# A change to a kernel

A Trainium2 kernel in raw Bass for eight cores. Each change is traced through the code before it is run; then its result is given, and at the end why.

## The inputs

From the reference program:

~~~python
D_MODEL = 1024
BATCH = 8
SEQ = 8192
DEPTH = 1
DEC_BATCH = 32
DEC_SEQ = 2048
PAST_LEN = 128
MIX_WIDTH = D_MODEL
W_A = MIX_WIDTH // 2
W_B = MIX_WIDTH - W_A
HEAD_DIM = 64
N_HEADS_A = W_A // HEAD_DIM
N_HEADS_B = W_B // HEAD_DIM
CONV_A = 3
CONV_B = 31
RMS_EPS = 1e-6
LN_EPS = 1e-5
IN_COLS = 4 * W_A + 3 * W_B
SPLITS = (W_A, 2 * W_A, 3 * W_A, 4 * W_A, 4 * W_A + W_B, 4 * W_A + 2 * W_B)
kernel_name = "hybrid_gated_conv_conformer_encoder"
def setup_inputs(seed: int = 0) -> dict:
    key = jax.random.key(seed)
    ks = jax.random.split(key, 16)
    f32 = jnp.float32
    D = D_MODEL
    x_prompt = jax.random.normal(ks[0], (BATCH, SEQ, D), f32)
    x_sample = jax.random.normal(ks[1], (DEC_BATCH, DEC_SEQ, D), f32)
    c_prompt = jax.random.normal(ks[2], (BATCH, D), f32)
    c_sample = jax.random.normal(ks[3], (DEC_BATCH, D), f32)
    norm_g = 1.0 + 0.02 * jax.random.normal(ks[4], (DEPTH, D), f32)
    w_ada = jax.random.normal(ks[5], (DEPTH, D, 3 * D), f32) * (D ** -0.5)
    b_ada = 0.02 * jax.random.normal(ks[6], (DEPTH, 3 * D), f32)
    w_in = jax.random.normal(ks[7], (DEPTH, D, IN_COLS), f32) * (D ** -0.5)
    conv_a_w = jax.random.normal(ks[8], (DEPTH, CONV_A, W_A), f32) * (CONV_A ** -0.5)
    conv_b_w = jax.random.normal(ks[9], (DEPTH, CONV_B, W_B), f32) * (CONV_B ** -0.5)
    conv_b_b = 0.02 * jax.random.normal(ks[10], (DEPTH, W_B), f32)
    ln_g = 1.0 + 0.02 * jax.random.normal(ks[11], (DEPTH, W_B), f32)
    ln_b = 0.02 * jax.random.normal(ks[12], (DEPTH, W_B), f32)
    w_out = jax.random.normal(ks[13], (DEPTH, MIX_WIDTH, D), f32) * (MIX_WIDTH ** -0.5)
    final_g = 1.0 + 0.02 * jax.random.normal(ks[14], (D,), f32)
    return {"x_prompt": x_prompt, "x_sample": x_sample, "c_prompt": c_prompt, "c_sample": c_sample,
            "norm_g": norm_g, "w_ada": w_ada, "b_ada": b_ada, "w_in": w_in,
            "conv_a_w": conv_a_w, "conv_b_w": conv_b_w, "conv_b_b": conv_b_b,
            "ln_g": ln_g, "ln_b": ln_b, "w_out": w_out, "final_g": final_g}
~~~

## The kernel

This version passes the check below. Parts that the changes do not touch are left out, as marked.

~~~python
import contextlib
import numpy as np
import concourse.bass as bass
import concourse.mybir as mybir
from concourse.bass_utils import run_bass_kernel_spmd
F32 = mybir.dt.float32
BF16 = mybir.dt.bfloat16
AF = mybir.ActivationFunctionType
ALU = mybir.AluOpType
D = 1024
NT = 512
# ... lines 12 to 26 stand in the diff
    tile_seq, tile_first, tile_last = [], [], []
    for s, cnt in enumerate(seq_tiles):
# ... lines 29 to 33 left out
    x_d = nc.dram_tensor("x", [n * NT, D], F32, kind="ExternalInput").ap()
    cT_d = nc.dram_tensor("cT", [D, nseq], F32, kind="ExternalInput").ap()
    ng_d = nc.dram_tensor("ngT", [128, 8], F32, kind="ExternalInput").ap()
    wada_d = nc.dram_tensor("w_ada", [D, 3 * D], F32, kind="ExternalInput").ap()
# ... lines 38 to 49 stand in the diff
    gate_d = nc.dram_tensor("gate_scratch", [nseq, D], F32).ap()
    with contextlib.ExitStack() as st:
        def sb(name, shape, dt):
            return st.enter_context(nc.sbuf_tensor(name, shape, dt))
        def ps(name, shape, dt):
            return st.enter_context(nc.psum_tensor(name, shape, dt))
        def sem(name):
# ... lines 57 to 63 stand in the diff
        gsT = sb("gsT", [128, 8, nseq], F32)
        shT = sb("shT", [128, 8, nseq], F32)
        fg_bc = sb("fg_bc", [128, D], F32)
        hraw = sb("hraw", [128, 8, NT], BF16)
        xs = [sb("xs%d" % i, [128, D], BF16) for i in range(2)]
# ... lines 69 to 82 stand in the diff
        CB0, RB0 = pb[4:8], pb[0:4]
# ... lines 84 to 104 stand in the diff
        rsA = vec[:, 58:62]
        ssE = vec[:, 62:70]
        msE = vec[:, 70:78]
# ... lines 108 to 123 left out
        hTv = hT[:].rearrange("p k n -> p (k n)").bitcast(F32)
        xtv = xt[:].rearrange("p k n -> p (k n)").bitcast(F32)
        x4 = xt[:].rearrange("p k n -> p (k n)").rearrange("p (q n) -> p q n", q=4)
        xblk = xt[:].rearrange("p (k a) n -> p k a n", a=4)
# ... lines 128 to 140 stand in the diff
        s_sa, s_ms, s_ra, s_xs = sem("a_square"), sem("a_ms"), sem("a_rs"), sem("xs_made")
        s_xt, s_hr = sem("blocks_turned"), sem("hraw_moved")
        s_tp, s_hT = sem("pe_transposed"), sem("hT_made")
# ... lines 144 to 155 stand in the diff
                order += [("a", 0, q) for q in range(4)] + [("a", 1, q) for q in range(4) if n > 1]
            elif i < n - 1:
# ... lines 158 to 162 left out
        for m, (kind, i, q) in enumerate(order):
# ... lines 164 to 180 left out
        def tensor_program(pe):
# ... lines 182 to 186 left out
            def transposes(kc, bank, half=0):
                pt = bank[:].bitcast(BF16)[:, half * NT:half * NT + NT]
# ... lines 189 to 191 left out
            def block0(name, banks, done):
                blk = mm_blocks[name]
# ... lines 194 to 209 left out
            def out_group(d, g):
                bank = out_bank(d, g)
                sub, h = g // 2, g % 2
                for kc in range(8):
                    if g == 0 and kc < 4:
                        pe.wait_ge(s_ca, 4 * d + kc + 1)
                    elif g == 0:
                        pe.wait_ge(s_yb, 4 * d + kc - 3)
# ... lines 218 to 233 stand in the diff
                pe.matmul(CB[j][:], lhsT=Bn[:], rhs=zq[j], start=False, stop=True, skip_group_check=True).then_inc(s_ct, 1)
            def var(c, j):
# ... lines 236 to 252 stand in the diff
                    pe.wait_ge(s_gs, 1)
                if kc == 7:
                    pe.wait_ge(s_cbs, 1)
# ... lines 256 to 273 left out
            for i in range(1, n + 2):
                cur, c, d = i < n, i - 1, i - 2
                if cur:
# ... lines 277 to 316 left out
                    for j in range(4):
# ... lines 318 to 324 left out
                        else:
# ... lines 326 to 334 stand in the diff
                        pe.wait_ge(s_sz, 4 * i + 4)
# ... lines 336 to 389 left out
        def scalar_program(act):
            def a_square(i, q):
                b, k = slot_of[("a", i, q)]
                act.wait_ge(s_xl[b], 16 * (k + 1))
# ... lines 394 to 400 stand in the diff
                    act.wait_ge(s_sa, 4 * i)
                act.activation(out=sq_junk[q % 2], in_=xb[b][:], func=AF.Square, accum_out=ssA[:, q:q + 1]).then_inc(s_sa, 1)
            def ln_out(c, j):
                act.wait_ge(s_nm, 4 * c + (3, 4, 3, 4)[j])
                if c == 0 and j == 0:
# ... lines 406 to 413 stand in the diff
                    src = (hTv, xtv)[q // 2][:, (q % 2) * D:(q % 2 + 1) * D]
                else:
                    src = xb[slot_of[("d", d, q)][0]][:]
# ... lines 417 to 421 left out
            def z_copy(c, j):
# ... lines 423 to 429 left out
                elif j == 2:
                    act.wait_ge(s_gst, 64)
                    act.wait_ge(s_wcd, 2)
                    act.wait_ge(s_wcp, 2)
# ... lines 434 to 446 stand in the diff
                act.activation(out=TR[j % 2][:], in_=vbank[:], func=AF.Ln, bias=LN_EPS, scale=1.0).then_inc(s_ln, 1)
                act.wait_ge(s_ln, 4 * c + j + 1)
                act.activation(out=TR[j % 2][:], in_=TR[j % 2][:], func=AF.Exp, scale=-0.5).then_inc(s_rs, 1)
            def pre_table(func, col):
                act.activation(out=dmy[:, col:col + 1], in_=ones[:, 0:1], func=func)
            act.wait_ge(s_ld["cT"], 16)
            act.activation(out=thc, in_=cT_sb, func=AF.Tanh, scale=0.5).then_inc(s_th0, 1)
# ... lines 454 to 456 left out
            for i in range(n + 2):
                cur, c, d = i < n, i - 1, i - 2
# ... lines 459 to 520 left out
        def vector_program(dve):
            def ms_a(i):
                dve.wait_ge(s_sa, 4 * i + 4)
# ... lines 524 to 557 stand in the diff
                    if c == 0:
# ... lines 559 to 576 stand in the diff
                return xb[slot_of[("d", d, q)][0]][:]
            def add(d, g):
# ... lines 579 to 614 left out
            def modulate_bank(i, kc, bank, half=0):
                s = tile_seq[i]
                dve.wait_ge(s_tp, kc + 1 if i == 0 else 8 * i + 2 * (kc // 2) + 2)
                dve.tensor_scalar(out=hT[:, kc, :], in0=bank[:].bitcast(BF16)[:, half * NT:half * NT + NT], scalar1=gsT[:, kc, s:s + 1], scalar2=shT[:, kc, s:s + 1],
                                  op0=ALU.mult, op1=ALU.add).then_inc(s_hT, 1)
            dve.wait_ge(s_th0, 1)
            dve.scalar_tensor_tensor(out=thc, in0=thc, scalar=1.0, in1=cT_sb, op0=ALU.add, op1=ALU.mult).then_inc(s_sct0, 1)
# ... lines 622 to 627 stand in the diff
            dve.wait_ge(s_modt, 1)
            dve.wait_ge(s_ld["badaT"], 16)
            btv = CB0[1][:].rearrange("p (c t h s) -> p t h c s", c=4, t=2, h=2)
            for h in range(2):
                dve.tensor_tensor(out=shT[:, 4 * h:4 * h + 4, :], in0=btv[:, 0, h, :, 0:nseq],
                                  in1=badaT[:, 0, 4 * h:4 * h + 4].unsqueeze(2).to_broadcast([128, 4, nseq]), op=ALU.add)
                dve.scalar_tensor_tensor(out=gsT[:, 4 * h:4 * h + 4, :], in0=btv[:, 1, h, :, 0:nseq], scalar=1.0,
                                         in1=badaT[:, 1, 4 * h:4 * h + 4].unsqueeze(2).to_broadcast([128, 4, nseq]),
                                         op0=ALU.add, op1=ALU.add).then_inc(s_gs0, 1)
            dve.wait_ge(s_gs0, 2)
# ... lines 638 to 644 stand in the diff
            for i in range(n + 2):
                cur, c, d = i < n, i - 1, i - 2
                for j in range(4):
                    if cur:
# ... lines 649 to 659 stand in the diff
                            fin_scale(d - 1, 2)
                        elif j == 1:
                            fin_ms(d - 1, 3)
                        elif j == 2:
                            fin_scale(d - 1, 3)
# ... lines 665 to 681 stand in the diff
                        dve.wait_ge(s_ai, 4 * i + j + 1)
                        if j == 0 and i == 1:
                            dve.wait_ge(s_wcp, 2)
# ... lines 685 to 696 stand in the diff
                        for g in range(4):
                            dve.tensor_tensor(out=gsb[32 * g:32 * g + nseq, 0:256], in0=RB[0][32 * g:32 * g + nseq, 0:256],
                                              in1=bgate[32 * g:32 * g + nseq, :], op=ALU.add).then_inc(s_gg, 1)
# ... lines 700 to 774 left out
        def gpsimd_program(pool):
            made = [0]
            def const(op):
                made[0] += 1
                op.then_inc(s_const, 1)
            def again():
                pool.wait_ge(s_const, made[0])
            def mk_ident(t):
# ... lines 783 to 798 stand in the diff
                                   in_=win_d[k2 * 256:(k2 + 1) * 256, blk * NT:(blk + 1) * NT].rearrange("(k p) n -> p k n", p=128)).then_inc(s_wi[blk][k2], 16)
            def rs_a(i):
# ... lines 801 to 809 left out
                for q in range(4):
# ... lines 811 to 815 left out
                    if q == 2 and i - 2 in folds:
# ... lines 817 to 825 stand in the diff
                pool.tensor_tensor(out=rsE[:, e:e + 1], in0=msE[:, e:e + 1], in1=mhalf[:, 0:1], op=ALU.pow).then_inc(s_re, 1)
            def product(i, kc):
                pool.wait_ge(s_fl[kc], 16 * (fold_no[i] + 1))
                pool.tensor_tensor(out=w_out_sb[:, kc, :], in0=stage_of(kc, i), in1=gate_bc, op=ALU.mult).then_inc(s_wo, 1)
# ... lines 830 to 842 stand in the diff
            const(pool.memset(mhalf, -0.5))
            again()
# ... lines 845 to 849 left out
            for i in range(n + 2):
                cur, c, d = i < n, i - 1, i - 2
# ... lines 852 to 865 left out
                    product(i - 1, 6)
# ... lines 867 to 875 stand in the diff
                    product(i - 1, 7)
# ... lines 877 to 885 left out
        def sync_program(sp):
            def small(t, dram, key):
                sp.dma_start(out=t, in_=dram).then_inc(s_ld[key], 16)
            def x_load(kind, i, q):
# ... lines 890 to 907 stand in the diff
                if i >= 3:
                    sp.wait_ge(s_hT, 8 * i)
                sp.wait_ge(s_xt, 4 * (i - 1))
                for r in range(4):
                    for a in range(4):
# ... lines 913 to 924 stand in the diff
                buf = wst[m % 4]
                if m < 8:
                    sp.dma_start(out=buf, in_=wada_d[m * 128:(m + 1) * 128, 0:2 * D]).then_inc(s_wa[m % 4], 16)
                else:
                    sp.dma_start(out=buf.rearrange("p (k n) -> p k n", k=2),
                                 in_=wada_d[(m - 8) * 256:(m - 7) * 256, 2 * D:3 * D].rearrange("(k p) n -> p k n", p=128)).then_inc(s_wa[m % 4], 16)
            def fold_load(i, kc):
                sp.dma_start(out=stage_of(kc, i), in_=wout_d[kc * 128:(kc + 1) * 128, :]).then_inc(s_fl[kc], 16)
# ... lines 933 to 935 left out
            for q in range(4):
# ... lines 937 to 946 stand in the diff
                w_ada_load(m)
            for i in range(n + 2):
                cur, c, d = i < n, i - 1, i - 2
# ... lines 950 to 955 stand in the diff
                    x_load("a", i + 1, 3)
                if i - 1 in folds:
                    if d - 1 >= 0:
                        sp.wait_ge(s_dd, 8 * d)
                    fold_load(i - 1, 5)
# ... lines 961 to 968 stand in the diff
                    sp.wait_ge(s_wi[2][3], 16)
# ... lines 970 to 972 left out
                    sp.wait_ge(s_wi[3][3], 16)
# ... lines 974 to 987 left out
                if i == n:
                    sp.wait_ge(s_mb, 4 * n)
# ... lines 990 to 996 stand in the diff
                    if i + 1 < n:
                        sp.wait_ge(s_hT, 8 * (i + 2))
                    sp.dma_start(out=gate_bc, in_=gate_d[folds[i]:folds[i] + 1, :].partition_broadcast(128)).then_inc(s_gl, 16)
                    sp.wait_ge(s_cv, 4 * i)
                    for kc in range(5):
# ... lines 1002 to 1007 stand in the diff
            y_store(n - 1, 2)
            y_store(n - 1, 3)
            for b in range(XBN):
                cnt = sum(1 for m, k in enumerate(order) if k[0] == "d" and m % XBN == b)
                if cnt:
                    sp.wait_ge(s_yst[b], 16 * cnt)
# ... lines 1014 to 1032 left out
def _core_inputs(k, x_prompt, x_sample, c_prompt, c_sample, shared):
    xs4 = x_sample[4 * k:4 * k + 4].reshape(-1, D)
    x = np.concatenate([x_prompt[k], xs4], axis=0)
    cT = np.ascontiguousarray(np.concatenate([c_prompt[k][None], c_sample[4 * k:4 * k + 4]], axis=0).T)
    m = {"x": np.ascontiguousarray(x, dtype=np.float32), "cT": cT.astype(np.float32)}
# ... lines 1038 to 1050 stand in the diff
        "ngT": f(np.asarray(norm_g)[0].reshape(8, 128).T),
# ... lines 1052 to 1064 stand in the diff
def kernel(x_prompt, x_sample, c_prompt, c_sample, norm_g, w_ada, b_ada, w_in,
           conv_a_w, conv_b_w, conv_b_b, ln_g, ln_b, w_out, final_g):
    x_prompt = np.asarray(x_prompt, dtype=np.float32)
# ... lines 1068 to 1081 left out
~~~

## The check

Each version is built for the chip and then run in the instruction-level simulator with its race detector on. The run must end, and the outputs must be finite and agree with the reference within bounds. A version can fail by a data race, a semaphore race, a deadlock, NaN or inf, wrong values, a read of memory that it has not written, or a refusal by the build. The simulator fills memory that was never written with NaN and refuses most reads of bytes that still belong to an earlier tile.

## Change 1, to the kernel above

~~~diff
--- before.py
+++ after.py
@@ -12,15 +12,16 @@
 INC = 3584
 KB = 31
 KA = 3
-NQ = 8
-UW = NT + 32
-XW = NT + 4 * (NQ - 1)
+NQ = 4
+NH = NT // 2
+HW = 8
+XW = NH + 4 * (NQ - 1)
 RMS_EPS = 1e-6
 LN_EPS = 1e-5
 N_CORES = 8
 SEQ_TILES = (16, 4, 4, 4, 4)
 XBN = 5
-N_CONST = 23
+N_CONST = 13
 def build_nc(seq_tiles=SEQ_TILES):
     nseq = len(seq_tiles)
     n = sum(seq_tiles)
@@ -38,12 +39,11 @@
     bada_d = nc.dram_tensor("b_ada", [1, 3 * D], F32, kind="ExternalInput").ap()
     badaT_d = nc.dram_tensor("badaT", [128, 16], F32, kind="ExternalInput").ap()
     win_d = nc.dram_tensor("w_in", [D, INC], F32, kind="ExternalInput").ap()
-    cbk_d = nc.dram_tensor("cbk", [128, 12], F32, kind="ExternalInput").ap()
     ca_d = nc.dram_tensor("caT", [128, 4 * KA], F32, kind="ExternalInput").ap()
-    wsel_d = nc.dram_tensor("wsel", [128, 4 * 4 * NQ], F32, kind="ExternalInput").ap()
-    cbb_d = nc.dram_tensor("cbbT", [128, 4], F32, kind="ExternalInput").ap()
-    lng_d = nc.dram_tensor("lngT", [128, 4], F32, kind="ExternalInput").ap()
-    lnb_d = nc.dram_tensor("lnbT", [128, 4], F32, kind="ExternalInput").ap()
+    wsel_d = nc.dram_tensor("wsel", [128, 4 * 8 * NQ * 2], F32, kind="ExternalInput").ap()
+    cbb_d = nc.dram_tensor("cbbT", [128, 8], F32, kind="ExternalInput").ap()
+    lng_d = nc.dram_tensor("lngT", [128, 8], F32, kind="ExternalInput").ap()
+    lnb_d = nc.dram_tensor("lnbT", [128, 8], F32, kind="ExternalInput").ap()
     wout_d = nc.dram_tensor("w_out", [D, D], F32, kind="ExternalInput").ap()
     fg_d = nc.dram_tensor("fg", [1, D], F32, kind="ExternalInput").ap()
     y_d = nc.dram_tensor("y", [n * NT, D], F32, kind="ExternalOutput").ap()
@@ -57,7 +57,7 @@
             return st.enter_context(nc.semaphore(name))
         w_in_sb = sb("w_in_sb", [128, 8, INC], BF16)
         w_out_sb = sb("w_out_sb", [128, 8, D], BF16)
-        WC = sb("WC", [128, 4, 4, NQ, 32], BF16)
+        WC = sb("WC", [128, 4, 8, NQ, 32], BF16)
         Bm = sb("Bm", [128, 128], BF16)
         Bn = sb("Bn", [128, 128], BF16)
         ident = sb("ident", [128, 128], BF16)
@@ -69,14 +69,15 @@
         xt = sb("xt", [128, 32, 128], BF16)
         hT = sb("hT", [128, 8, NT], BF16)
         yT = [sb("yT%d" % i, [128, 8, NT], BF16) for i in range(3)]
-        u_sb = [sb("u%d" % i, [128, 4, UW], BF16) for i in range(2)]
-        X = sb("X", [128, 4, 4, XW], BF16)
+        u_sb = [sb("u%d" % i, [128, 4, 2, NH + 2 * HW], BF16) for i in range(2)]
+        X = sb("X", [128, 8, 4, XW], BF16)
         t1_sb = [sb("t1%d" % i, [128, 4, NT + 2], BF16) for i in range(2)]
         sqb = [sb("sq%d" % i, [128, NT], BF16) for i in range(3)]
         xb = [sb("xb%d" % i, [128, D], F32) for i in range(XBN)]
         TA = [sb("TA%d" % i, [128, NT], F32) for i in range(2)]
         TC = sb("TC", [128, NT], F32)
         TR = [sb("TR%d" % i, [128, NT], F32) for i in range(2)]
+        ZS = [sb("ZS%d" % i, [128, NT], F32) for i in range(2)]
         vec = sb("vec", [128, 86], F32)
         pb = [ps("pb%d" % i, [128, NT], F32) for i in range(8)]
         CB, RB = pb[0:4], pb[4:8]
@@ -84,21 +85,21 @@
         zq = [t[:] for t in sqb] + [xs[1][:, 0:NT]]
         bgate = sqb[0][:].bitcast(F32)
         scT = sqb[1][:].bitcast(F32).rearrange("p (k s) -> p k s", k=8)
-        wsel = sqb[2][:].bitcast(F32)[:, 0:16 * NQ].rearrange("p (j g q) -> p j g q", j=4, g=4)
+        wsel = sqb[2][:].bitcast(F32).rearrange("p (j a f) -> p j a f", j=4, f=2)
         t1f = t1_sb[1][:].rearrange("p j n -> p (j n)").bitcast(F32)
         identf, Cm = t1f[:, 0:128], t1f[:, 128:256]
         cT_sb = t1f[:, 256:256 + 8 * nseq].rearrange("p (k s) -> p k s", k=8)
         thc = t1f[:, 320:320 + 8 * nseq].rearrange("p (k s) -> p k s", k=8)
-        dg, ngT, cbb = t1f[:, 400:432], t1f[:, 432:440], t1f[:, 456:460]
+        dg, ngT, cbb = t1f[:, 400:416], t1f[:, 432:440], t1f[:, 456:464]
+        par = t1f[0:2, 464:592]
         badaT = t1f[:, 440:456].rearrange("p (t k) -> p t k", t=2)
         mod_sb, gsb = TC, sqb[2][:].bitcast(F32)
         ones = vec[:, 0:8]
         mhalf = vec[:, 8:12]
         caT = vec[:, 12:24]
-        cbk = vec[:, 24:36]
-        lng = vec[:, 36:40]
-        lnb = vec[:, 40:44]
-        cbs = vec[:, 44:48]
+        lng = vec[:, 24:32]
+        lnb = vec[:, 32:40]
+        cbs = vec[:, 40:48]
         dmy = vec[:, 48:50]
         ssA = vec[:, 50:54]
         msA = vec[:, 54:58]
@@ -128,13 +129,13 @@
         sq_junk = [t[:].bitcast(BF16) for t in TR]
         s_const, s_cst2 = sem("const_made"), sem("const_late")
         s_th0, s_sct0, s_sct, s_sctz = sem("tanh_c"), sem("silu_c_half"), sem("silu_c"), sem("silu_c_zero")
-        s_ld = {k: sem("ld_" + k) for k in ("cT", "ngT", "badaT", "wsel", "cbb", "caT", "cbk", "lng", "lnb", "fg")}
+        s_ld = {k: sem("ld_" + k) for k in ("cT", "ngT", "badaT", "wsel", "cbb", "caT", "lng", "lnb", "fg")}
         s_wa = [sem("w_ada%d" % i) for i in range(4)]
         s_ldb = sem("b_gate")
         s_wi = [[sem("w_in%d_%d" % (b, k)) for k in range(4)] for b in range(7)]
         s_mod, s_modc, s_modt, s_gs0, s_gs, s_gt, s_gg, s_gst = (sem("mod_mm"), sem("mod_copy"), sem("mod_tr"), sem("gs_part"), sem("gs_made"),
                                                                 sem("gate_mm"), sem("gate_add"), sem("gate_stored"))
-        s_cbm, s_cbs, s_cbk, s_wcd, s_wcp = sem("cb_mm"), sem("cbs_made"), sem("cbk_half"), sem("wc_dve"), sem("wc_pool")
+        s_par, s_bm, s_cbm, s_cbs, s_wcd, s_wcp = sem("parity_mm"), sem("means_made"), sem("cb_mm"), sem("cbs_made"), sem("wc_dve"), sem("wc_pool")
         s_xl = [sem("x_loaded%d" % b) for b in range(XBN)]
         s_yst = [sem("y_stored%d" % b) for b in range(XBN)]
         s_xll, s_ysl = [sem("xlast%d" % i) for i in range(4)], [sem("ylast%d" % i) for i in range(4)]
@@ -144,12 +145,14 @@
         s_mg, s_mv, s_ma, s_mc, s_mzb, s_mza, s_mb = (sem("mm_g"), sem("mm_v"), sem("mm_a"), sem("mm_c"), sem("mm_zb"), sem("mm_za"), sem("mm_b"))
         s_th, s_ai, s_gb, s_sz = sem("tanh_g"), sem("a_copied"), sem("gb_made"), sem("silu_za")
         s_u, s_uh, s_t1, s_t1h, s_ga = sem("u_made"), sem("u_halo"), sem("t1_made"), sem("t1_halo"), sem("ga_made")
-        s_xf, s_cl0, s_cl = sem("X_filled"), sem("conv_tail_part"), sem("conv_tail")
+        s_xf, s_zm = sem("X_filled"), sem("z_moved")
         s_cap, s_ca = sem("conv_a_part"), sem("yA_made")
         s_cv, s_zc, s_ct, s_sq, s_vr, s_ln, s_rs, s_nm, s_so, s_yb = (sem("conv_done"), sem("z_copied"), sem("centred"), sem("squared"), sem("var_done"),
                                                                      sem("ln_var"), sem("rstd"), sem("normed"), sem("silu_z"), sem("yB_made"))
         s_dd, s_ad, s_sf, s_me, s_re, s_fs = sem("out_mm"), sem("res_added"), sem("y_squared"), sem("y_ms"), sem("y_rs"), sem("y_scaled")
         s_gl, s_fl, s_wo = sem("gate_bc"), [sem("wout_stage%d" % k) for k in range(8)], sem("w_out_made")
+        def tile_rows(dram, i, q):
+            return dram[i * NT:(i + 1) * NT, :].rearrange("(h p f) d -> f h p d", h=2, f=2)[q // 2, q % 2]
         order = []
         for i in range(n + 2):
             if i == 0:
@@ -218,16 +221,14 @@
                     m = pe.matmul(bank[:], lhsT=yT[d % 3][:, kc, sub * 128:(sub + 1) * 128], rhs=w_out_sb[:, kc, h * NT:(h + 1) * NT],
                                   start=(kc == 0), stop=(kc == 7))
                 m.then_inc(s_dd, 1)
-            def conv(c, j, begun):
-                nq = NQ - 1 if begun else NQ
-                if begun:
-                    pe.wait_ge(s_cl, 4 * c + j + 1)
-                else:
+            def conv(c, j):
+                if c >= 1:
                     pe.wait_ge(s_so, 4 * (c - 1) + j + 1)
-                for q in range(nq):
-                    for g in range(4):
-                        m = pe.matmul(CB[j][32 * g:32 * g + 32, :], lhsT=WC[:, j, g, q, :], rhs=X[:, j, g, 4 * q:4 * q + NT],
-                                      start=(q == 0 and not begun), stop=(q == nq - 1), tile_position=(0, 32 * g), skip_group_check=begun)
+                for h in range(2):
+                    for q in range(NQ):
+                        for k in range(4):
+                            m = pe.matmul(CB[j][32 * k:32 * k + 32, h * NH:(h + 1) * NH], lhsT=WC[:, j, 4 * h + k, q, :], rhs=X[:, 4 * h + k, j, 4 * q:4 * q + NH],
+                                          start=(q == 0 and h == 0), stop=(q == NQ - 1), tile_position=(0, 32 * k), skip_group_check=True)
                 m.then_inc(s_cv, 1)
             def centre(c, j):
                 pe.wait_ge(s_zc, 4 * c + j + 1)
@@ -236,17 +237,19 @@
                 bank = var_bank(c, j)
                 pe.wait_ge(s_sq, 4 * c + j + 1)
                 pe.matmul(bank[:], lhsT=Bm[:], rhs=zq[j], start=True, stop=True).then_inc(s_vr, 1)
+            pe.wait_ge(s_const, N_CONST)
+            pe.matmul(CB0[2][:, 0:128], lhsT=par, rhs=par, start=True, stop=True).then_inc(s_par, 1)
             pe.wait_ge(s_sct, 1)
             for kc in range(8):
                 pe.wait_ge(s_wa[kc % 4], 16 * (kc // 4 + 1))
                 strips(CB0[0], kc, lambda g, kc=kc: wst[kc % 4][:, g * NT:(g + 1) * NT], NT, s_mod)
-            pe.wait_ge(s_const, N_CONST)
             pe.wait_ge(s_modc, 1)
             for k in range(4):
                 m = pe.transpose(out=CB0[1][:, k * 128:(k + 1) * 128], in_=mod_sb[:, k * 128:(k + 1) * 128], identity=identf)
             m.then_inc(s_modt, 1)
             pe.wait_ge(s_ld["cbb"], 16)
-            pe.matmul(CB0[2][:, 0:4], lhsT=Cm, rhs=cbb, start=True, stop=True).then_inc(s_cbm, 1)
+            pe.wait_ge(s_bm, 3)
+            pe.matmul(CB0[2][:, 128:136], lhsT=Cm, rhs=cbb, start=True, stop=True).then_inc(s_cbm, 1)
             pe.wait_ge(s_xs, 4)
             for kc in range(8):
                 if kc == 6:
@@ -326,9 +329,9 @@
                             pe.wait_ge(s_ga, 4 * i + j - 1)
                         group("b", i, j, RB[(2 * j + 1) % 4], s_mb)
                 if c < n:
-                    pe.wait_ge(s_xf, 256 * (c + 1))
-                    for j in range(4):
-                        conv(c, j, cur)
+                    pe.wait_ge(s_xf, 128 * (c + 1))
+                    for j in range(4):
+                        conv(c, j)
                     centre(c, 0)
                     centre(c, 1)
                     if cur:
@@ -394,7 +397,7 @@
                 if i >= 1:
                     act.wait_ge(s_ms, i)
                 if i >= 3:
-                    act.wait_ge(s_yb, 4 * (i - 3) + 3 + q % 2)
+                    act.wait_ge(s_zm, 64 * (4 * (i - 3) + 3 + q % 2))
                 if q >= 2:
                     act.wait_ge(s_sa, 4 * i + q - 1)
                 elif i >= 1:
@@ -406,8 +409,11 @@
                     act.wait_ge(s_ld["lng"], 16)
                     act.wait_ge(s_ld["lnb"], 16)
                 if j >= 2:
-                    act.wait_ge(s_yb, 4 * c + j - 1)
-                act.activation(out=TR[j % 2][:], in_=CB[j][:], func=AF.Silu, scale=lng[:, j:j + 1], bias=lnb[:, j:j + 1]).then_inc(s_so, 1)
+                    act.wait_ge(s_zm, 64 * (4 * c + j - 1))
+                for h in range(2):
+                    hs = slice(h * NH, (h + 1) * NH)
+                    m = act.activation(out=TR[j % 2][:, hs], in_=CB[j][:, hs], func=AF.Silu, scale=lng[:, 2 * j + h:2 * j + h + 1], bias=lnb[:, 2 * j + h:2 * j + h + 1])
+                m.then_inc(s_so, 1)
             def fin_square(d, q):
                 act.wait_ge(s_ad, 8 * d + 2 * q + 2)
                 if d == n - 1:
@@ -434,13 +440,16 @@
                 act.activation(out=zq[j], in_=CB[j][:], func=AF.Copy).then_inc(s_zc, 1)
             def square(c, j):
                 act.wait_ge(s_ct, 4 * c + j + 1)
-                act.activation(out=zq[j], in_=CB[j][:], func=AF.Square, bias=cbs[:, j:j + 1], scale=1.0).then_inc(s_sq, 1)
+                for h in range(2):
+                    hs = slice(h * NH, (h + 1) * NH)
+                    m = act.activation(out=zq[j][:, hs], in_=CB[j][:, hs], func=AF.Square, bias=cbs[:, 2 * j + h:2 * j + h + 1], scale=1.0)
+                m.then_inc(s_sq, 1)
             def rstd(c, j):
                 act.wait_ge(s_vr, 4 * c + j + 1)
                 if j >= 2:
                     act.wait_ge(s_nm, 4 * c + j - 1)
                 elif c >= 1:
-                    act.wait_ge(s_yb, 4 * (c - 1) + j + 3)
+                    act.wait_ge(s_zm, 64 * (4 * (c - 1) + j + 3))
                 if j < 2:
                     act.wait_ge(s_sa, 4 * min(c + 3, n))
                 vbank = var_bank(c, j)
@@ -524,34 +533,31 @@
                 if i >= 1:
                     dve.wait_ge(s_ra, i)
                 dve.tensor_scalar(out=msA, in0=ssA, scalar1=1.0 / D, scalar2=RMS_EPS, op0=ALU.mult, op1=ALU.add).then_inc(s_ms, 1)
-            def halo(i, bufs, w, made, done):
-                cur_, prv = bufs[i % 2], bufs[1 - i % 2]
-                dve.wait_ge(made, 4 * i + 4)
+            def u_halo(i):
+                cu, pu = u_sb[i % 2], u_sb[1 - i % 2]
+                dve.wait_ge(s_u, 4 * i + 4)
                 if tile_first[i]:
-                    m = dve.memset(cur_[:, :, 0:w], 0.0)
+                    m = dve.memset(cu[:, :, :, 0:HW], 0.0)
                 else:
-                    dve.tensor_copy(out=prv[:, :, NT + w:NT + 2 * w], in_=cur_[:, :, w:2 * w])
-                    m = dve.tensor_copy(out=cur_[:, :, 0:w], in_=prv[:, :, NT:NT + w])
+                    dve.tensor_copy(out=pu[:, :, :, NH + HW:NH + 2 * HW], in_=cu[:, :, :, HW:2 * HW])
+                    m = dve.tensor_copy(out=cu[:, :, :, 0:HW], in_=pu[:, :, :, NH:NH + HW])
                 if tile_last[i]:
-                    m = dve.memset(cur_[:, :, NT + w:NT + 2 * w], 0.0)
-                m.then_inc(done, 1)
-            def conv_tail(c, j):
-                u = u_sb[c % 2]
-                if j == 0:
-                    dve.wait_ge(s_uh, c + 2)
-                if c >= 1:
-                    dve.wait_ge(s_so, 4 * (c - 1) + j + 1)
-                elif j == 0:
-                    dve.wait_ge(s_cbk, 1)
-                dve.tensor_scalar(out=CB[j][:], in0=u[:, j, 28:28 + NT], scalar1=cbk[:, 3 * j:3 * j + 1], scalar2=None, op0=ALU.mult).then_inc(s_cl0, 1)
-                dve.wait_ge(s_cl0, 8 * c + 2 * j + 1)
-                dve.scalar_tensor_tensor(out=CB[j][:], in0=u[:, j, 29:29 + NT], scalar=cbk[:, 3 * j + 1:3 * j + 2], in1=CB[j][:],
-                                         op0=ALU.mult, op1=ALU.add).then_inc(s_cl0, 1)
-                dve.wait_ge(s_cl0, 8 * c + 2 * j + 2)
-                dve.scalar_tensor_tensor(out=CB[j][:], in0=u[:, j, 30:30 + NT], scalar=cbk[:, 3 * j + 2:3 * j + 3], in1=CB[j][:],
-                                         op0=ALU.mult, op1=ALU.add).then_inc(s_cl, 1)
+                    m = dve.memset(cu[:, :, :, NH + HW:NH + 2 * HW], 0.0)
+                m.then_inc(s_uh, 1)
+            def t1_halo(i):
+                ct, pt = t1_sb[i % 2], t1_sb[1 - i % 2]
+                dve.wait_ge(s_t1, 4 * i + 4)
+                if tile_first[i]:
+                    m = dve.memset(ct[:, :, 0:1], 0.0)
+                else:
+                    dve.tensor_copy(out=pt[:, :, NT + 1:NT + 2], in_=ct[:, :, NH + 1:NH + 2])
+                    m = dve.tensor_copy(out=ct[:, :, 0:1], in_=pt[:, :, NH:NH + 1])
+                if tile_last[i]:
+                    m = dve.memset(ct[:, :, NT + 1:NT + 2], 0.0)
+                m.then_inc(s_t1h, 1)
             def conv_a(c, j):
-                t1 = t1_sb[c % 2]
+                t1 = t1_sb[c % 2][:, j, :].rearrange("p (f m) -> p f m", f=2)
+                acc = TC[:].rearrange("p (f m) -> p f m", f=2)
                 w = lambda k: caT[:, j * KA + k:j * KA + k + 1]
                 if j == 0:
                     dve.wait_ge(s_t1h, min(c + 2, n))
@@ -559,18 +565,22 @@
                         dve.wait_ge(s_ld["caT"], 16)
                 if 4 * c + j >= 1:
                     dve.wait_ge(s_ca, 4 * c + j)
-                dve.tensor_scalar(out=TC[:], in0=t1[:, j, 0:NT], scalar1=w(0), scalar2=None, op0=ALU.mult).then_inc(s_cap, 1)
+                dve.tensor_scalar(out=acc[:, 0, :], in0=t1[:, 1, 0:NH], scalar1=w(1), scalar2=None, op0=ALU.mult)
+                dve.tensor_scalar(out=acc[:, 1, :], in0=t1[:, 0, 1:NH + 1], scalar1=w(1), scalar2=None, op0=ALU.mult).then_inc(s_cap, 1)
                 dve.wait_ge(s_cap, 12 * c + 3 * j + 1)
-                dve.scalar_tensor_tensor(out=TC[:], in0=t1[:, j, 1:1 + NT], scalar=w(1), in1=TC[:], op0=ALU.mult, op1=ALU.add).then_inc(s_cap, 1)
+                dve.scalar_tensor_tensor(out=acc, in0=t1[:, :, 0:NH], scalar=w(0), in1=acc, op0=ALU.mult, op1=ALU.add).then_inc(s_cap, 1)
                 dve.wait_ge(s_cap, 12 * c + 3 * j + 2)
-                dve.scalar_tensor_tensor(out=TC[:], in0=t1[:, j, 2:2 + NT], scalar=w(2), in1=TC[:], op0=ALU.mult, op1=ALU.add).then_inc(s_cap, 1)
+                dve.scalar_tensor_tensor(out=acc, in0=t1[:, :, 1:NH + 1], scalar=w(2), in1=acc, op0=ALU.mult, op1=ALU.add).then_inc(s_cap, 1)
                 dve.wait_ge(s_cap, 12 * c + 3 * j + 3)
                 dve.wait_ge(s_ga, 4 * c + j + 1)
                 dve.tensor_tensor(out=yT[c % 3][:, j, :], in0=TC[:], in1=yT[c % 3][:, j, :], op=ALU.mult).then_inc(s_ca, 1)
             def norm(c, j):
                 dve.wait_ge(s_rs, 4 * c + j + 1)
-                dve.scalar_tensor_tensor(out=CB[j][:], in0=CB[j][:], scalar=cbs[:, j:j + 1], in1=TR[j % 2][:],
-                                         op0=ALU.add, op1=ALU.mult).then_inc(s_nm, 1)
+                for h in range(2):
+                    hs = slice(h * NH, (h + 1) * NH)
+                    m = dve.scalar_tensor_tensor(out=CB[j][:, hs], in0=CB[j][:, hs], scalar=cbs[:, 2 * j + h:2 * j + h + 1], in1=TR[j % 2][:, hs],
+                                                 op0=ALU.add, op1=ALU.mult)
+                m.then_inc(s_nm, 1)
             def rows(d, q):
                 if d == n - 1:
                     return (hTv, xtv)[q // 2][:, (q % 2) * D:(q % 2 + 1) * D]
@@ -622,6 +632,10 @@
             dve.wait_ge(s_sct0, 1)
             dve.wait_ge(s_sctz, 1)
             dve.tensor_scalar(out=scT[:, :, 0:nseq], in0=thc, scalar1=0.5, scalar2=None, op0=ALU.mult).then_inc(s_sct, 1)
+            dve.wait_ge(s_par, 1)
+            dve.tensor_scalar(out=Bm[:], in0=CB0[2][:, 0:128], scalar1=1.0 / 64, scalar2=None, op0=ALU.mult).then_inc(s_bm, 1)
+            dve.tensor_scalar(out=Bn[:], in0=CB0[2][:, 0:128], scalar1=-1.0 / 64, scalar2=None, op0=ALU.mult).then_inc(s_bm, 1)
+            dve.scalar_tensor_tensor(out=Cm, in0=CB0[2][:, 0:128], scalar=-1.0 / 64, in1=identf, op0=ALU.mult, op1=ALU.add).then_inc(s_bm, 1)
             ms_a(0)
             dve.wait_ge(s_mod, 8)
             dve.tensor_copy(out=mod_sb[:], in_=CB0[0][:]).then_inc(s_modc, 1)
@@ -638,7 +652,7 @@
             dve.wait_ge(s_ld["ngT"], 16)
             dve.tensor_tensor(out=gsT[:], in0=gsT[:], in1=ngT.unsqueeze(2).to_broadcast([128, 8, nseq]), op=ALU.mult).then_inc(s_gs, 1)
             dve.wait_ge(s_cbm, 1)
-            dve.tensor_copy(out=cbs, in_=CB0[2][:, 0:4]).then_inc(s_cbs, 1)
+            dve.tensor_copy(out=cbs, in_=CB0[2][:, 128:136]).then_inc(s_cbs, 1)
             dve.wait_ge(s_gs, 1)
             for kc in range(8):
                 modulate_bank(0, kc, pb[(kc + 7) % 8])
@@ -649,11 +663,12 @@
                         dve.wait_ge(s_mv, 4 * i + j + 1)
                         dve.wait_ge(s_th, 4 * i + j + 1)
                         if i >= 2:
-                            dve.wait_ge(s_xf, 256 * (i - 1))
+                            dve.wait_ge(s_xf, 128 * (i - 1))
                         elif j == 0:
                             dve.wait_ge(s_const, N_CONST)
                         vbank = CB0[j] if i == 0 else RB[(2 * j + 1) % 4]
-                        dve.scalar_tensor_tensor(out=u_sb[i % 2][:, j, 15:15 + NT], in0=TA[j % 2][:], scalar=1.0, in1=vbank[:],
+                        dve.scalar_tensor_tensor(out=u_sb[i % 2][:, j, :, HW:HW + NH], in0=TA[j % 2][:].rearrange("p (f m) -> p f m", f=2), scalar=1.0,
+                                                 in1=vbank[:].rearrange("p (f m) -> p f m", f=2),
                                                  op0=ALU.add, op1=ALU.mult).then_inc(s_u, 1)
                     if d >= 1:
                         if j == 0:
@@ -665,17 +680,15 @@
                     if j == 1 and 0 <= d < n - 1 and d not in whole_a:
                         conv_a(d, 2)
                 if cur:
-                    halo(i, u_sb, 15, s_u, s_uh)
+                    u_halo(i)
                 if 0 <= d < n - 1 and d not in whole_a:
                     conv_a(d, 3)
                 if i == 0:
-                    dve.wait_ge(s_ld["cbk"], 16)
                     dve.wait_ge(s_ld["wsel"], 16)
-                    dve.tensor_scalar(out=cbk, in0=cbk, scalar1=0.5, scalar2=None, op0=ALU.mult).then_inc(s_cbk, 1)
                     for j in (0, 2):
-                        dve.tensor_tensor(out=WC[:, j].rearrange("p g q c -> p (g q) c"),
-                                          in0=wsel[:, j].rearrange("p g q -> p (g q)").unsqueeze(2).to_broadcast([128, 4 * NQ, 32]),
-                                          in1=dg.unsqueeze(1).to_broadcast([128, 4 * NQ, 32]), op=ALU.mult).then_inc(s_wcd, 1)
+                        dve.tensor_tensor(out=WC[:, j].rearrange("p g q (c f) -> p (g q) c f", f=2),
+                                          in0=wsel[:, j].unsqueeze(2).to_broadcast([128, 8 * NQ, 16, 2]),
+                                          in1=dg.unsqueeze(1).unsqueeze(3).to_broadcast([128, 8 * NQ, 16, 2]), op=ALU.mult).then_inc(s_wcd, 1)
                 if cur:
                     for j in range(4):
                         dve.wait_ge(s_mc, 4 * i + j + 1)
@@ -685,12 +698,12 @@
                         elif j == 0 and i >= 2:
                             dve.wait_ge(s_cap, 12 * (i - 1))
                         cbank = CB0[j] if i == 0 else RB[(2 * j + 1) % 4]
-                        dve.tensor_tensor(out=t1_sb[i % 2][:, j, 1:1 + NT], in0=cbank[:], in1=TA[j % 2][:], op=ALU.mult).then_inc(s_t1, 1)
+                        dve.tensor_tensor(out=t1_sb[i % 2][:, j, NH + 1:NT + 1], in0=cbank[:, 0:NH], in1=TA[j % 2][:, 0:NH], op=ALU.mult)
+                        dve.tensor_tensor(out=t1_sb[i % 2][:, j, 1:NH + 1], in0=cbank[:, NH:NT], in1=TA[j % 2][:, NH:NT], op=ALU.mult).then_inc(s_t1, 1)
                         if i >= 1:
                             if j == 2 and i < n - 1:
                                 ms_a(i + 1)
-                            conv_tail(c, j)
-                    halo(i, t1_sb, 1, s_t1, s_t1h)
+                    t1_halo(i)
                     if i == 1:
                         dve.wait_ge(s_gt, 8)
                         dve.wait_ge(s_ldb, 64)
@@ -783,16 +796,6 @@
                 const(pool.memset(t, 0.0))
                 again()
                 const(pool.affine_select(out=t, in_=t, compare_op=ALU.not_equal, fill=1.0, base=0, pattern=[[-1, 128]], channel_multiplier=1))
-            def mk_block(t, val, diag=None):
-                const(pool.memset(t, val))
-                again()
-                const(pool.affine_select(out=t[:, 0:64], in_=t[:, 0:64], compare_op=ALU.is_ge, fill=0.0, base=63,
-                                         pattern=[[0, 64]], channel_multiplier=-1))
-                const(pool.affine_select(out=t[:, 64:128], in_=t[:, 64:128], compare_op=ALU.is_ge, fill=0.0, base=-64,
-                                         pattern=[[0, 64]], channel_multiplier=1))
-                if diag is not None:
-                    again()
-                    const(pool.affine_select(out=t, in_=t, compare_op=ALU.not_equal, fill=diag, base=0, pattern=[[-1, 128]], channel_multiplier=1))
             def load_w_in(blk):
                 for k2 in range(4):
                     pool.dma_start(out=w_in_sb[:, 2 * k2:2 * k2 + 2, blk * NT:(blk + 1) * NT],
@@ -817,9 +820,9 @@
                         product(i - 2, 7)
                     pool.tensor_scalar(out=x4[:, q, :] if i < 2 else xs[q % 2][:], in0=xb[b][:], scalar1=rsA[:, q:q + 1], scalar2=1.0, op0=ALU.mult, op1=ALU.mult).then_inc(s_xs, 1)
             def y_b(c, j):
-                pool.wait_ge(s_so, 4 * c + j + 1)
+                pool.wait_ge(s_zm, 64 * (4 * c + j + 1))
                 pool.wait_ge(s_gb, 4 * c + j + 1)
-                pool.tensor_tensor(out=yT[c % 3][:, 4 + j, :], in0=TR[j % 2][:], in1=yT[c % 3][:, 4 + j, :], op=ALU.mult).then_inc(s_yb, 1)
+                pool.tensor_tensor(out=yT[c % 3][:, 4 + j, :], in0=ZS[j % 2][:], in1=yT[c % 3][:, 4 + j, :], op=ALU.mult).then_inc(s_yb, 1)
             def fin_rs(d, q):
                 e = (4 * d + q) % 8
                 pool.wait_ge(s_me, 4 * d + q + 1)
@@ -830,13 +833,15 @@
             pool.memset(scT, 0.0).then_inc(s_sctz, 1)
             mk_ident(ident[:])
             mk_ident(identf)
-            mk_block(Cm, -1.0 / 64, diag=63.0 / 64)
-            mk_block(Bm[:], 1.0 / 64)
-            mk_block(Bn[:], -1.0 / 64)
-            const(pool.memset(dg, 0.0))
-            for k4 in range(4):
-                again()
-                const(pool.affine_select(out=dg, in_=dg, compare_op=ALU.not_equal, fill=0.5, base=-32 * k4, pattern=[[-1, 32]], channel_multiplier=1))
+            const(pool.memset(par, 0.0))
+            again()
+            const(pool.affine_select(out=par.rearrange("p (a f) -> p a f", f=2), in_=par.rearrange("p (a f) -> p a f", f=2), compare_op=ALU.not_equal,
+                                     fill=1.0, base=0, pattern=[[0, 64], [-1, 2]], channel_multiplier=1))
+            const(pool.memset(dg, 0.5))
+            again()
+            const(pool.affine_select(out=dg, in_=dg, compare_op=ALU.is_ge, fill=0.0, base=0, pattern=[[-8, 16]], channel_multiplier=1))
+            again()
+            const(pool.affine_select(out=dg, in_=dg, compare_op=ALU.is_ge, fill=0.0, base=7, pattern=[[8, 16]], channel_multiplier=-1))
             for t in u_sb:
                 const(pool.memset(t[:], 0.0))
             const(pool.memset(ones, 1.0))
@@ -867,9 +872,9 @@
                 if i == 0:
                     pool.wait_ge(s_ld["wsel"], 16)
                     for j in (1, 3):
-                        pool.tensor_tensor(out=WC[:, j].rearrange("p g q c -> p (g q) c"),
-                                           in0=wsel[:, j].rearrange("p g q -> p (g q)").unsqueeze(2).to_broadcast([128, 4 * NQ, 32]),
-                                           in1=dg.unsqueeze(1).to_broadcast([128, 4 * NQ, 32]), op=ALU.mult).then_inc(s_wcp, 1)
+                        pool.tensor_tensor(out=WC[:, j].rearrange("p g q (c f) -> p (g q) c f", f=2),
+                                          in0=wsel[:, j].unsqueeze(2).to_broadcast([128, 8 * NQ, 16, 2]),
+                                          in1=dg.unsqueeze(1).unsqueeze(3).to_broadcast([128, 8 * NQ, 16, 2]), op=ALU.mult).then_inc(s_wcp, 1)
                 if i + 1 < n:
                     rs_a(i + 1)
                 elif i - 1 in folds:
@@ -890,18 +895,23 @@
                 b, k = slot_of[(kind, i, q)]
                 if (kind, i, q) in freed:
                     sp.wait_ge(*freed[(kind, i, q)])
-                r = i * NT + q * 128
-                sp.dma_start(out=xb[b][:], in_=x_d[r:r + 128, :]).then_inc(s_xl[b], 16)
+                sp.dma_start(out=xb[b][:], in_=tile_rows(x_d, i, q)).then_inc(s_xl[b], 16)
             def x_fill(c):
                 sp.wait_ge(s_uh, min(c + 2, n))
                 if c >= 1:
                     sp.wait_ge(s_cv, 4 * c)
                 if c in folds:
                     sp.wait_ge(s_wo, 8 * fold_no[c] + 5)
-                u = u_sb[c % 2]
-                for g in range(4):
-                    for k4 in range(4):
-                        sp.dma_start(out=X[32 * k4:32 * k4 + 32, :, g, :], in_=u[32 * g:32 * g + 32, :, k4:k4 + XW]).then_inc(s_xf, 16)
+                for k in range(8):
+                    f, o = (0, (k + 1) // 2) if k % 2 else (1, k // 2)
+                    sp.dma_start(out=X[k::8], in_=u_sb[c % 2][:, :, f, o:o + XW]).then_inc(s_xf, 16)
+            def z_moves(c, j):
+                sp.wait_ge(s_so, 4 * c + j + 1)
+                if 4 * c + j >= 2:
+                    sp.wait_ge(s_yb, 4 * c + j - 1)
+                for h in range(2):
+                    for f in range(2):
+                        sp.dma_start(out=ZS[j % 2][64 * h:64 * h + 64, f * NH:(f + 1) * NH], in_=TR[j % 2][f::2, h * NH:(h + 1) * NH]).then_inc(s_zm, 16)
             def move_blocks(i):
                 if i - 2 in folds:
                     sp.wait_ge(s_wo, 8 * (fold_no[i - 2] + 1))
@@ -913,12 +923,11 @@
                         sp.dma_start(out=hraw[32 * a:32 * a + 32, :, 128 * r:128 * r + 128], in_=xblk[32 * r:32 * r + 32, :, a, :]).then_inc(s_hr, 16)
             def y_store(d, q):
                 sp.wait_ge(s_fs, 4 * d + q + 1)
-                r = d * NT + q * 128
                 if d == n - 1:
-                    sp.dma_start(out=y_d[r:r + 128, :], in_=(hTv, xtv)[q // 2][:, (q % 2) * D:(q % 2 + 1) * D]).then_inc(s_ysl[q], 16)
+                    sp.dma_start(out=tile_rows(y_d, d, q), in_=(hTv, xtv)[q // 2][:, (q % 2) * D:(q % 2 + 1) * D]).then_inc(s_ysl[q], 16)
                 else:
                     b, k = slot_of[("d", d, q)]
-                    sp.dma_start(out=y_d[r:r + 128, :], in_=xb[b][:]).then_inc(s_yst[b], 16)
+                    sp.dma_start(out=tile_rows(y_d, d, q), in_=xb[b][:]).then_inc(s_yst[b], 16)
             def w_ada_load(m):
                 if m >= 4:
                     sp.wait_ge(s_mod, min(m - 3, 8))
@@ -937,10 +946,9 @@
                 x_load("a", 0, q)
             small(ngT, ng_d, "ngT")
             small(badaT, badaT_d.rearrange("p (t k) -> p t k", t=2), "badaT")
-            small(wsel, wsel_d.rearrange("p (j g q) -> p j g q", j=4, g=4), "wsel")
+            small(wsel, wsel_d.rearrange("p (j a f) -> p j a f", j=4, f=2), "wsel")
             small(cbb, cbb_d, "cbb")
             small(caT, ca_d, "caT")
-            small(cbk, cbk_d, "cbk")
             small(lng, lng_d, "lng")
             small(lnb, lnb_d, "lnb")
             for m in range(4, 8):
@@ -950,6 +958,8 @@
                 if 1 <= i < n - 1:
                     for q in range(3):
                         x_load("a", i + 1, q)
+                if 2 <= i <= n:
+                    z_moves(i - 2, 0)
                 if d >= 1:
                     y_store(d - 1, 2)
                 if 1 <= i < n - 1:
@@ -961,8 +971,13 @@
                     fold_load(i - 1, 6)
                     sp.wait_ge(s_wo, 8 * fold_no[i - 1] + 1)
                     fold_load(i - 1, 7)
+                if 2 <= i <= n:
+                    z_moves(i - 2, 1)
+                    z_moves(i - 2, 2)
                 if d >= 1:
                     y_store(d - 1, 3)
+                if 2 <= i <= n:
+                    z_moves(i - 2, 3)
                 if 1 <= i < n:
                     x_fill(i - 1)
                 if i == 0:
@@ -990,7 +1005,7 @@
                     sp.wait_ge(s_hr, 256 * (n - 2))
                     for q in range(4):
                         sp.dma_start(out=(hTv, xtv)[q // 2][:, (q % 2) * D:(q % 2 + 1) * D],
-                                     in_=x_d[(n - 1) * NT + q * 128:(n - 1) * NT + (q + 1) * 128, :]).then_inc(s_xll[q], 16)
+                                     in_=tile_rows(x_d, n - 1, q)).then_inc(s_xll[q], 16)
                 if i in folds:
                     if i == 1:
                         sp.wait_ge(s_gst, 64)
@@ -1002,6 +1017,9 @@
                         fold_load(i, kc)
                 if i == n - 1:
                     x_fill(i)
+                if i == n:
+                    for j in range(4):
+                        z_moves(n - 1, j)
                 if d >= 0:
                     y_store(d, 0)
                     y_store(d, 1)
@@ -1038,13 +1056,23 @@
     m.update(shared)
     return m
 def _wsel(w):
-    out = np.zeros((4, 32, 4, 4, NQ), np.float32)
-    wk = w.reshape(KB, 4, 4, 32)
+    out = np.zeros((16, 8, 4, 8, NQ, 2), np.float32)
+    wk = w.reshape(KB, 4, 8, 16)
     for q in range(NQ):
-        for k4 in range(4):
-            if 4 * q + k4 < KB:
-                out[k4, :, :, :, q] = wk[4 * q + k4].transpose(2, 0, 1)
-    return np.ascontiguousarray(out.reshape(128, 4 * 4 * NQ))
+        for s in range(8):
+            for f in range(2):
+                if 0 <= 8 * q + s - f < KB:
+                    out[:, s, :, :, q, f] = wk[8 * q + s - f].transpose(2, 0, 1)
+    return np.ascontiguousarray(out.reshape(128, 4 * 8 * NQ * 2))
+def _phase_rows(v):
+    r = np.asarray(v, dtype=np.float32).reshape(4, 2, 4, 16).transpose(2, 3, 0, 1)
+    return np.repeat(r.reshape(64, 8), 2, axis=0)
+def _w_in(w):
+    w = np.array(w, dtype=np.float32)
+    for blk in (4, 5):
+        cols = w[:, blk * NT:(blk + 1) * NT].reshape(D, 4, 8, 16)
+        w[:, blk * NT:(blk + 1) * NT] = cols.transpose(0, 1, 3, 2).reshape(D, NT)
+    return w
 def _shared(norm_g, w_ada, b_ada, w_in, conv_a_w, conv_b_w, conv_b_b, ln_g, ln_b, w_out, final_g):
     f = lambda a: np.ascontiguousarray(np.asarray(a, dtype=np.float32))
     return {
@@ -1052,13 +1080,12 @@
         "w_ada": f(np.asarray(w_ada)[0]),
         "b_ada": f(np.asarray(b_ada)[0].reshape(1, 3 * D)),
         "badaT": f(np.asarray(b_ada)[0][:2 * D].reshape(16, 128).T),
-        "w_in": f(np.asarray(w_in)[0]),
+        "w_in": f(_w_in(np.asarray(w_in)[0])),
         "caT": f(np.asarray(conv_a_w)[0].reshape(KA, 4, 128).transpose(2, 1, 0).reshape(128, 4 * KA)),
         "wsel": _wsel(np.asarray(conv_b_w, dtype=np.float32)[0]),
-        "cbk": f(np.asarray(conv_b_w)[0][28:31].reshape(3, 4, 128).transpose(2, 1, 0).reshape(128, 12)),
-        "cbbT": f(np.asarray(conv_b_b)[0].reshape(4, 128).T),
-        "lngT": f(np.asarray(ln_g)[0].reshape(4, 128).T),
-        "lnbT": f(np.asarray(ln_b)[0].reshape(4, 128).T),
+        "cbbT": f(_phase_rows(np.asarray(conv_b_b)[0])),
+        "lngT": f(_phase_rows(np.asarray(ln_g)[0])),
+        "lnbT": f(_phase_rows(np.asarray(ln_b)[0])),
         "w_out": f(np.asarray(w_out)[0]),
         "fg": f(np.asarray(final_g).reshape(1, D)),
     }
~~~

### Trace

1. The hunks in order.
 - Constants: NQ=4, NH=256, HW=8, XW=268, N_CONST=13.
 - DRAM: `cbk` goes; wsel becomes 256 wide, and cbb, lng and lnb 8 wide.
 - SBUF: WC, u_sb and X are reshaped; two `ZS` tiles are added; views in t1f and vec move.
 - Semaphores: s_par, s_bm and s_zm arrive; s_cbk, s_cl0 and s_cl go.
 - `tile_rows` reorders x and y rows by token parity.
 - PE: conv runs per half, a parity matmul goes into CB0[2], cbb uses columns 128:136, and s_xf counts 128 per tile.
 - ACT: ln_out and square split into halves; three waits move from s_yb to s_zm.
 - DVE: u_halo, t1_halo, conv_a, norm, u, t1 and WC change; Bm, Bn and Cm are made here; conv_tail goes.
 - Pool: par and dg are rebuilt; y_b waits s_zm and reads ZS.
 - SP: x_fill has 8 DMAs; z_moves is new.
 - Host: wsel, `_phase_rows` and `_w_in` change.

2. N_CONST. The two idents give 4, par 2, dg 3, u_sb 2, ones 1, mhalf 1. The sum is 13, as declared.

3. Space, in bytes per partition: w_in 57344, w_out 16384, WC 8192, Bm/Bn/ident 768, gsT/shT 320, fg_bc 4096, hraw 8192, xs 4096, xt 8192, hT 8192, yT 24576, u 8704, X 17152, t1 8224, sqb 3072, xb 20480, TA 4096, TC 2048, TR 4096, ZS 4096, vec 344. The sum is 212664. The Trainium skill's SBUF page gives about 208 KiB usable, about 212,800 bytes, so only about 150 bytes remain. Rounding to 32 bytes stays under it. It fits, narrowly.

4. Constants at start-up. par holds 1 where p equals f, so par.T @ par is the same-parity matrix; Bm, Bn and Cm are scaled from it. Could the cbb matmul meet a DVE read in bank CB0[2]? PE runs `pe.wait_ge(s_bm, 3)` first, which closes it. DVE reads identf only after s_par, and PE raised that after `pe.wait_ge(s_const, N_CONST)`. In t1f, dg ends at 416, cbb spans 456:464 and par 464:592, all inside 1028 words with no overlap.

5. Convolution values. Column f*256+m of a tile is token 2m+f. Tap 8q+s-f needs token 2(m+4q)+s-15. For odd s that is phase 0 at buffer index m+4q+(s+1)/2, and for even s phase 1 at m+4q+s/2; both equal the `f, o` of x_fill. The largest source end is 4+268=272, the row length. The weights with `0 <= 8*q+s-f < KB` agree, and dg selects c'=p//8 at 0.5. X[k::8] is [16,8,4,268] against [128,4,268]: equal element counts in the same order, with partitions in dim 0 on each side. Whether the builder wants equal shapes is not printed.

6. PSUM bits. For each quadrant the first matmul has q=0, h=0, start=True and clears the bank's bits there. The h=1, q=0 matmul has start=False, meets clear bits and overwrites. centre then adds. This agrees with the skill's PSUM page.

7. CB ownership. With conv_tail's s_so wait gone, `if c >= 1: pe.wait_ge(s_so, 4 * (c - 1) + j + 1)` guards bank j. For c=0, `s_xf` 128 needs s_uh 2, thus s_u 8 and s_th 8, and PE has already passed tile 1's s_ga waits. Some tile 0 groups are left out; nothing printed breaks this.

8. conv_a. Slot 0 is token -1, slots 1..256 odd tokens, 257..512 even tokens, 513 the next even one. t1[0,m]=x[2m-1] and t1[1,m]=x[2m]. The first two products use w1 on x[2m] and x[2m+1]; w0 and w2 follow on views 0:NH and 1:NH+1. Correct. s_cap still rises 3 per (c,j). t1_halo copies slot 257 forward to the previous tile's 513, and slot 256 of the previous tile to slot 0: correct.

9. Operand forms. WC's write has three free dims, [32,16,2]; in0 steps (2,0,1) and in1 (0,1,0). These are within a three-dimension pattern on DVE and Pool. wsel fills sqb[2]'s 256 words exactly.

10. Normalisation layout. CB row 32k+2c+f with half h is channel 64h+16k+c of group j. Same-parity rows are 64 channels of one head, and `_phase_rows` gives column 2j+h. z_moves takes TR[f::2] half h into ZS rows 64h.. and columns f*256.., the natural order for y_b. Correct.

11. ZS reuse. z_moves(c,j) waits s_yb 4c+j-1, so y_b(c,j-2) has finished with ZS[j%2]. Closed by that line.

12. Is s_zm sound as a shared count? Each z_moves raises it by 4*16=64. y_b(c,0) waits `64 * (4 * c + 1)`. For c=0 that is 64, meant to stand for z_moves(0,0). z_moves(0,1) waits only s_so≥2, as 4c+j=1 skips the s_yb wait. SP waits for no s_zm between them, so their eight DMAs may be in flight together.

13. Could s_so≥2 imply that z_moves(0,0) landed? ln_out(0,1) waits `s_nm` 4; the s_zm wait is under `if j >= 2`. norm(0,3) needs s_rs 4, whose rstd has s_zm waits only for j<2 with c≥1. No link to z_moves(0,0) appears. The printed waits between the two calls on SP concern y_store of an earlier tile, x buffers and folds; the freed table is unseen, but those buffers do not hold ZS.

14. So s_zm can reach 64 from, say, 48 out of z_moves(0,0) and 16 out of z_moves(0,1). The skill's DMA page says completion is not FIFO per issuing engine, and that two DMAs in flight sharing one semaphore can let a wait pass early. y_b(0,0) could then read a ZS quarter not yet landed, and ln_out(0,2) could overwrite TR[0] while it is still being moved.

15. Middle trip, c=5: z_moves(5,1) waits s_so 22 and s_yb 20, the latter only y_b(4,3). y_b(5,0) waits 64*21=1344, which z_moves(5,1) can help meet. z_moves(5,2) waits s_yb 21 and s_so 23, not z_moves(5,1), so y_b(5,1)'s 1408 is equally open. At the last tile, i==n issues z_moves(n-1,0..3) with the same waits.

16. Does the kernel elsewhere share like this? s_xf is shared by 8 DMAs, but the next fill waits s_cv 4c, after PE has consumed the full count. s_fl, s_wi, s_xll, s_ysl and s_xl are split per slot. s_zm alone lets two batches overlap under partial-count waits.

17. Deadlock: y_b, ln_out(c,2) and a_square(i) need z_moves that SP issues in an iteration whose printed waits lie earlier; no cycle is visible.

18. Weighing. The layout arithmetic holds throughout and space fits by about 150 bytes. The open fault is s_zm: two batches in flight on one semaphore, with waits that either can meet, on every tile. It also leaves the ZS and TR accesses unordered, but the ambiguous count comes first. A semaphore race is forecast.

Verdict before the run: it fails with a semaphore race (chance of passing: 24 in 100).

### Result

The version failed with a semaphore race.

~~~text
SemaphoreRace: Activation (I-16182) waits for semaphore $205 z_moved >= 64, which can be met by SP (I-27082) (incremented it to 16), SP (I-27083) (incremented it to 32), SP (I-27084) (incremented it to 48), SP (I-27085) (incremented it to 64) and also by SP (I-27093) (incremented it to 80), SP (I-27094) (incremented it to 96), SP (I-27095) (incremented it to 112), SP (I-27096) (incremented it to 128): on hardware the wait may pass after either.
~~~

## Trying a fix

Steps 12 to 14 found this. The message's wait for z_moved at 64 is an Activation one that stands for z_moves(0,0): I-27082 to I-27085 bring 16 to 64. I-27093 to I-27096, bringing 80 to 128, are z_moves(0,1). Each ZS slot needs its own count at all four waits.

~~~diff
--- before.py
+++ after.py
@@ -146,5 +146,5 @@
         s_th, s_ai, s_gb, s_sz = sem("tanh_g"), sem("a_copied"), sem("gb_made"), sem("silu_za")
         s_u, s_uh, s_t1, s_t1h, s_ga = sem("u_made"), sem("u_halo"), sem("t1_made"), sem("t1_halo"), sem("ga_made")
-        s_xf, s_zm = sem("X_filled"), sem("z_moved")
+        s_xf, s_zm = sem("X_filled"), [sem("z_moved%d" % p) for p in range(2)]
         s_cap, s_ca = sem("conv_a_part"), sem("yA_made")
         s_cv, s_zc, s_ct, s_sq, s_vr, s_ln, s_rs, s_nm, s_so, s_yb = (sem("conv_done"), sem("z_copied"), sem("centred"), sem("squared"), sem("var_done"),
@@ -398,5 +398,5 @@
                     act.wait_ge(s_ms, i)
                 if i >= 3:
-                    act.wait_ge(s_zm, 64 * (4 * (i - 3) + 3 + q % 2))
+                    act.wait_ge(s_zm[q % 2], 128 * (i - 2))
                 if q >= 2:
                     act.wait_ge(s_sa, 4 * i + q - 1)
@@ -410,5 +410,5 @@
                     act.wait_ge(s_ld["lnb"], 16)
                 if j >= 2:
-                    act.wait_ge(s_zm, 64 * (4 * c + j - 1))
+                    act.wait_ge(s_zm[j % 2], 64 * (2 * c + j // 2))
                 for h in range(2):
                     hs = slice(h * NH, (h + 1) * NH)
@@ -450,5 +450,5 @@
                     act.wait_ge(s_nm, 4 * c + j - 1)
                 elif c >= 1:
-                    act.wait_ge(s_zm, 64 * (4 * (c - 1) + j + 3))
+                    act.wait_ge(s_zm[j % 2], 128 * c)
                 if j < 2:
                     act.wait_ge(s_sa, 4 * min(c + 3, n))
@@ -821,5 +821,5 @@
                     pool.tensor_scalar(out=x4[:, q, :] if i < 2 else xs[q % 2][:], in0=xb[b][:], scalar1=rsA[:, q:q + 1], scalar2=1.0, op0=ALU.mult, op1=ALU.mult).then_inc(s_xs, 1)
             def y_b(c, j):
-                pool.wait_ge(s_zm, 64 * (4 * c + j + 1))
+                pool.wait_ge(s_zm[j % 2], 64 * (2 * c + j // 2 + 1))
                 pool.wait_ge(s_gb, 4 * c + j + 1)
                 pool.tensor_tensor(out=yT[c % 3][:, 4 + j, :], in0=ZS[j % 2][:], in1=yT[c % 3][:, 4 + j, :], op=ALU.mult).then_inc(s_yb, 1)
@@ -912,5 +912,5 @@
                 for h in range(2):
                     for f in range(2):
-                        sp.dma_start(out=ZS[j % 2][64 * h:64 * h + 64, f * NH:(f + 1) * NH], in_=TR[j % 2][f::2, h * NH:(h + 1) * NH]).then_inc(s_zm, 16)
+                        sp.dma_start(out=ZS[j % 2][64 * h:64 * h + 64, f * NH:(f + 1) * NH], in_=TR[j % 2][f::2, h * NH:(h + 1) * NH]).then_inc(s_zm[j % 2], 16)
             def move_blocks(i):
                 if i - 2 in folds:
~~~

Within one parity, z_moves(c,j) waits for y_b of the previous batch, which waited for that batch's whole count, so later increments follow the counted ones. Each batch still adds 64, two per tile and slot, and one semaphore more is used. No wait is made later. The left-out order of Pool and SP could still hide a deadlock, and the access patterns of the moves are untested for values, so a second fault remains possible. Chance of passing: 70 in 100.

The patched version passed the check.

The run confirms that one semaphore per parity ends the race, and that the space, the moves' values and the left-out order of Pool and SP hold in the check; the patched version was not run on a chip. The patch cures the fault. `z_moves` of the two parities may still overlap, and nothing of the change is given up. The four rewritten waits and the increment were tested only together. "Needs its own count" was too strict: a wait on SP at the head of `z_moves` for the full count of the batch before would also order the increments, at the price of the overlap between batches; it was not tried.

## Why change 1 failed

The deciding rule is the one behind the message: on a semaphore raised only by DMAs, an increment that a wait does not count must be ordered after that wait or after the increments that it counts. The four of `z_moves(0,1)` were ordered after neither. The Trainium skill's DMA page agrees: two DMAs in flight on one semaphore can let a wait pass early, seen on trn2 as stale partitions. Before the change, `y_b` read TR itself, and Activation waited for s_yb, raised by Pool alone after each read.

On a chip. A chip can be harmed: TR[0] overwritten during the move, or `y_b` reading a ZS quarter not yet landed (not run).

The trace in hindsight. The forecast was right. Steps 12 to 14 decided it, and they hold; step 14 names `ln_out(0,2)`, the reported waiter, though step 12 began from `y_b`. Step 13 was incomplete: it dismissed the fold waits by their buffers, but s_wo is raised by Pool products, whose place relative to `y_b` is left out; the message settles that no order results. Step 16's "s_zm alone" rests on left-out waits, such as those on s_hr. The pass bears out steps 3, 5 and 17 (space, X fill shapes, no deadlock). The unordered ZS and TR accesses of step 18 are gone in the patched version, by the same lines.

To carry over. When consumer waits move to a DMA-incremented semaphore shared by alternating buffers, check that each batch's increments are ordered after the waits on the previous batch of that semaphore, or after that batch's full count has arrived. If neither holds, add such an order or give each buffer its own semaphore, on which one of the two holds.
